# A change to a kernel

A Trainium2 kernel in raw Bass. Each change is traced through the code before it is run; then its result is given, and at the end why.

## The inputs

From the reference program:

~~~python
D_MODEL = 1024
BATCH = 1
SEQ = 1024
DEPTH = 1
DEC_BATCH = 8
DEC_SEQ = 1
PAST_LEN = 8192
PAGE_SIZE = 128
HGRN_HEADS = 4
HGRN_DK = 128
HGRN_DV = 128
HGRN_KEY_WIDTH = HGRN_HEADS * HGRN_DK
HGRN_VAL_WIDTH = HGRN_HEADS * HGRN_DV
CHUNK = 32
CONV_WIDTH = 512
CONV_K = 3
IN_WIDTH = 2 * HGRN_KEY_WIDTH + 2 * HGRN_VAL_WIDTH + 3 * CONV_WIDTH + 2 * D_MODEL
N_EXPERTS = 64
TOP_K = 8
N_GROUPS = 8
TOPK_GROUPS = 4
EXPERT_FF = 256
SHARED_FF = 256
ROUTED_SCALE = 2.5
MOE_BLOCK = 128
NORM_EPS = 1e-6
kernel_name = "hgrn2_shortconv_moe_adaln_decode_step"
_drawn_inputs = setup_inputs
def setup_inputs(seed: int = 0) -> dict:
    key = jax.random.key(seed)
    ks = jax.random.split(key, 32)
    nrm = lambda k, shape, scale: jax.random.normal(k, shape, jnp.float32) * scale
    D = D_MODEL
    return {
        "x_prompt": nrm(ks[0], (BATCH, SEQ, D), 1.0),
        "x_sample": nrm(ks[1], (DEC_BATCH, DEC_SEQ, D), 1.0),
        "state_hgrn": nrm(ks[2], (DEPTH, DEC_BATCH, HGRN_HEADS, HGRN_DK, HGRN_DV), 0.3),
        "state_conv": nrm(ks[3], (DEPTH, DEC_BATCH, CONV_K - 1, CONV_WIDTH), 1.0),
        "c_prompt": nrm(ks[4], (BATCH, D), 1.0),
        "c_sample": nrm(ks[5], (DEC_BATCH, D), 1.0),
        "w_ada": nrm(ks[6], (DEPTH, D, 6 * D), 0.5 * D ** -0.5),
        "b_ada": nrm(ks[7], (DEPTH, 6 * D), 0.02),
        "norm_mix_g": 1.0 + nrm(ks[8], (DEPTH, D), 0.02),
        "norm_ffn_g": 1.0 + nrm(ks[9], (DEPTH, D), 0.02),
        "w_in": nrm(ks[10], (DEPTH, D, IN_WIDTH), D ** -0.5),
        "lb_logits": nrm(ks[11], (DEPTH + 1, HGRN_KEY_WIDTH), 0.3),
        "hgrn_norm_g": 1.0 + nrm(ks[12], (DEPTH, HGRN_HEADS, HGRN_DV), 0.02),
        "conv_w": nrm(ks[13], (DEPTH, CONV_K, CONV_WIDTH), CONV_K ** -0.5),
        "conv_b": nrm(ks[14], (DEPTH, CONV_WIDTH), 0.02),
        "w_out_hgrn": nrm(ks[15], (DEPTH, HGRN_VAL_WIDTH, D), HGRN_VAL_WIDTH ** -0.5),
        "w_out_conv": nrm(ks[16], (DEPTH, CONV_WIDTH, D), CONV_WIDTH ** -0.5),
        "w_o": nrm(ks[17], (DEPTH, D, D), D ** -0.5),
        "w_router": nrm(ks[18], (DEPTH, D, N_EXPERTS), D ** -0.5),
        "router_bias": nrm(ks[19], (DEPTH, N_EXPERTS), 0.01),
        "w_exp_gate": nrm(ks[20], (DEPTH, N_EXPERTS, D, EXPERT_FF), D ** -0.5),
        "w_exp_up": nrm(ks[21], (DEPTH, N_EXPERTS, D, EXPERT_FF), D ** -0.5),
        "w_exp_down": nrm(ks[22], (DEPTH, N_EXPERTS, EXPERT_FF, D), EXPERT_FF ** -0.5),
        "w_sh_gate": nrm(ks[23], (DEPTH, D, SHARED_FF), D ** -0.5),
        "w_sh_up": nrm(ks[24], (DEPTH, D, SHARED_FF), D ** -0.5),
        "w_sh_down": nrm(ks[25], (DEPTH, SHARED_FF, D), SHARED_FF ** -0.5),
        "final_norm_g": 1.0 + nrm(ks[26], (D,), 0.02),
    }
def setup_inputs(seed=0):
    import zlib
    import numpy as np
    out = dict(_drawn_inputs(seed))
    spreads = {}
    factors = {'hgrn_norm_g': 6.661, 'conv_b': 5.257, 'final_norm_g': 2.766}
    for name, (base, spread) in spreads.items():
        noise = np.random.default_rng([zlib.crc32(name.encode()), seed]).standard_normal(out[name].shape)
        drawn = base * np.exp(spread * noise) if base else spread * noise
        out[name] = __import__('jax').numpy.asarray(drawn.astype(out[name].dtype))
    for name, factor in factors.items():
        out[name] = (out[name] * factor).astype(out[name].dtype)
    return out
~~~

## The kernel

This version passes the check below. Parts that the changes do not touch are left out, as marked.

~~~python
import math
from contextlib import ExitStack
import numpy as np
import concourse.bass as bass
from concourse import mybir
ALU = mybir.AluOpType
ACT = mybir.ActivationFunctionType
AX = mybir.AxisListType
F32 = mybir.dt.float32
F32R = mybir.dt.float32r
BF16 = mybir.dt.bfloat16
F16 = mybir.dt.float16
I32 = mybir.dt.int32
U32 = mybir.dt.uint32
P = 128
D = 1024
# ... lines 17 to 19 left out
TT = T + NS
TILES = T // P + 1
PIECE = TT // 3
# ... lines 23 to 30 left out
E = 64
EG = 8
FF = 256
TOPK, TOPG = 8, 4
SCALE = 2.5
EPS = 1e-6
ROW0 = 1
ROWS = ROW0 + TT
LAST_ROW = ROWS - 1
XW = D + E
ITEMS = 2 * E
GRP = E // EG
CROWS = 32
# ... lines 44 to 50 stand in the diff
COLUMNS = (4, 5, 6, 3, 0, 1, 2)
def rows_of(t):
    return P if t < TILES - 1 else NS
class Steps:
    def __init__(self, eng, sem):
        self.eng, self.sem, self.n, self.shift = eng, sem, 0, 0
    def run(self, ins):
        ins.then_inc(self.sem, 1)
        self.n += 1
    def settle(self):
        self.eng.wait_ge(self.sem, self.shift + self.n)
    def link(self, ins):
# ... lines 63 to 65 left out
        self.at, self.per = self.n, per
# ... lines 67 to 71 left out
def layer(nc, a, o):
    with ExitStack() as top:
        stages = [top.enter_context(ExitStack()), top.enter_context(ExitStack())]
        held, past = [], []
        def sem(name):
            held.append(stages[0].enter_context(nc.semaphore(name)))
            return held[-1]
# ... lines 79 to 86 left out
        def sb(name, shape, dt=F32, ctx=top, side=None):
            return ctx.enter_context(nc.sbuf_tensor(name, shape, dt, side=side))
        banks = [top.enter_context(nc.psum_tensor(f"bank{i}", [P, 512], F32)) for i in range(8)]
# ... lines 90 to 94 left out
        xe_d = nc.dram_tensor("xe_d", [ROWS, XW], F32).ap()
# ... lines 96 to 99 left out
        at = -(-nc.sbuf_base // 32) * 32
        hT = sb("hT", [P, KD, TT], ctx=trunk)
        hT_hi = nc.alloc_sbuf_tensor_at("hT_hi", [P, KD, TT], F32R, offset=at)
# ... lines 103 to 111 left out
        split = top.enter_context(ExitStack())
# ... lines 113 to 115 left out
        w_hi = [sb("w_hi0", [P, 2, KD, P], F32R, early, "right")]
        w_lo = [sb("w_lo0", [P, 2, KD, P], F32R, early, "right")]
# ... lines 118 to 126 left out
        with ExitStack() as c1:
# ... lines 128 to 151 left out
            with nc.Block() as block:
# ... lines 153 to 172 left out
                def _(pool):
# ... lines 174 to 181 left out
                    pool.tensor_copy(w_hi[0][:, 0], w_raw[:]).then_inc(w0_hi, 1)
                    pool.wait_ge(w0_hi, 1)
                    pool.tensor_tensor(w_lo[0][:, 0], w_raw[:], w_hi[0][:, 0], ALU.subtract).then_inc(w0_lo, 1)
                @block.scalar
                def _(act):
# ... lines 187 to 210 left out
                    for k in range(KD):
# ... lines 212 to 215 left out
                        act.activation(hT_hi[:, k, 0:T], hraw[:, k % 3, :], ACT.Copy).then_inc(hi_ok, 1)
# ... lines 217 to 219 left out
                        if k == 6:
                            act.wait_ge(smp_ok, 1)
                            act.activation(hT_hi[:, :, T:], hsmp[:], ACT.Copy).then_inc(smp_hi_ok, 1)
# ... lines 223 to 274 left out
                def _(dve):
# ... lines 276 to 290 left out
                    dve.sem_inc(par_T, 1)
# ... lines 292 to 295 left out
                    def shift_and_scale(half):
                        dve.wait_ge(modT_ps, half + 1)
                        turned = banks[6 + half][:].rearrange("p (k c) -> p k c", c=CROWS)[:, :, 0:NS + 1]
# ... lines 299 to 314 left out
                    def rest(k):
                        dve.wait_ge(hi_ok, k + 1)
                        dve.tensor_tensor(hT_lo[:, k, 0:T], hraw[:, k % 3, :], hT_hi[:, k, 0:T], ALU.subtract).then_inc(lo_ok, 1)
# ... lines 318 to 337 left out
                    dve.tensor_tensor(hT_lo[:, :, T:], hsmp[:], hT_hi[:, :, T:], ALU.subtract).then_inc(lo_ok, 1)
        with ExitStack() as c2:
# ... lines 340 to 343 left out
            with ExitStack() as c3:
# ... lines 345 to 347 left out
                gate_t = [nc.alloc_sbuf_tensor_at(f"gate{j}", [P, 2, TT], F32, offset=at3 + j * 2 * TT * 4) for j in range(2)]
                wo_t = [nc.alloc_sbuf_tensor_at(f"wo{j}", [P, 2, CH, P], F32, offset=at3 + 4 * TT * 4 + j * 2 * CH * P * 4)
# ... lines 350 to 352 left out
                with ExitStack() as c4:
                    next_stage()
                    project_in(nc, tidy, a, c4, sb, sem, banks, par, ident, w_in, hT_hi, hT_lo, qT, fT, gT, bT, vv, u_end, w_raw,
                               w_hi, w_lo, g_d, b_d, (O_LB, O_CW, O_CB))
# ... lines 357 to 360 left out
                def load_branch(sp, t, j):
                    for x in range(2):
                        sp.dma_start(wo_t[j][:, x], out_w[x][:, :, bass.ds(t * P, P)]).then_inc(w_ok[j], 16)
                        sp.dma_start(gate_t[j][:, x, :], gates_d[bass.ds(t + x * KD, 1)].rearrange(
# ... lines 365 to 367 left out
            split.close()
            w01 = [nc.alloc_sbuf_tensor_at(f"wo_first_{x}", [P, 2, D], F32R, offset=spilled + j * 2 * D * 4)
                   for j, x in enumerate(("hi", "lo"))]
# ... lines 371 to 377 left out
                  wo_t, gate_t, w_ok, load_branch, w01, w01_ok, mod_out)
        next_stage()
        output_and_norm(nc, tidy, a, sb, sem, banks, ident, eps, mod_d, x2_d, xe_d, x_rows, hT_hi, mT_lo, wo_raw, wo_in, w01, mod_out, hT)
        mix.close()
        with ExitStack() as c5:
            def far(name, shape, dt=F32):
                return sb(name, shape, dt, c5, "right")
            wdn = far("wexp_down", [P, RING, FF // P, D])
            wexp = far("wexp", [P, RING, 2, KD * FF])
            table = far("table", [1, ITEMS + AHEAD, 2], I32)
            starts = far("starts", [1, E], I32)
# ... lines 389 to 395 stand in the diff
            gat = [top.enter_context(nc.semaphore(f"gat{b}")) for b in range(RING)]
            routing(nc, tidy, a, sb, sem, banks, ident, hT, xe_d, acc_d, table, starts, total, lists, ix, xg, gat, wexp, wdn,
                    up_in, down_in)
            trunk.close()
            next_stage()
            experts(nc, tidy, a, sb, sem, banks, ident, xe_d, acc_d, table, starts, total, lists, ix, xg, gat, wexp, wdn, up_in,
                    down_in, o, eps, x2_d, mod_d)
def project_in(nc, tidy, a, ctx, sb, sem, banks, par, ident, w_in, hT_hi, hT_lo, qT, fT, gT, bT, vv, u_end, raw, w_hi, w_lo,
               g_d, b_d, offsets):
    O_LB, O_CW, O_CB = offsets
    cvT = sb("cvT", [P, CH, TT], ctx=ctx)
    w_hi = w_hi + [sb("w_hi1", [P, 2, KD, P], F32R, ctx)]
    w_lo = w_lo + [sb("w_lo1", [P, 2, KD, P], F32R, ctx)]
# ... lines 409 to 415 left out
    raw_in, hi_ok, w_ready, w_used = (sem(n) for n in "raw_in w_hi_ok w_ready w_used".split())
    passed = sem("w_passed")
    ps_full, ps_read = sem("proj_full"), sem("proj_read")
    cs_in, cT_ps, cT_ok, lb_ok, yb_ok, spilled_ok = (sem("pj_" + n) for n in "cs cT cTc lb yb spill".split())
# ... lines 420 to 425 left out
    with nc.Block() as block:
# ... lines 427 to 442 left out
        def _(pool):
            tidy(pool)
            pool.sem_inc(hi_ok, 1)
            for c in range(1, CH):
                pool.wait_ge(raw_in, 16 * c)
                pool.tensor_copy(w_hi[c // 2][:, c % 2], raw[:]).then_inc(hi_ok, 1)
            with pool.Fori(1, PASSES) as i:
                for c in range(CH):
                    pool.wait_ge(raw_in, i * (16 * CH) + 16 * c)
                    pool.wait_ge(w_used, i * CH + c + 1)
                    pool.sem_inc(passed, 1)
                    pool.tensor_copy(w_hi[c // 2][:, c % 2], raw[:]).then_inc(hi_ok, 1)
        @block.tensor
        def _(pe):
            pe.sem_inc(w_used, CH)
# ... lines 458 to 484 left out
            for j in range(2):
                pe.wait_ge(w_ready, 6 * CH + 2 * j + 2)
                for t in range(TILES):
# ... lines 488 to 491 left out
                    terms(banks[r % NB][0:m, 0:2 * P].rearrange("p (c n) -> p c n", n=P),
                          lambda k: hT_hi[:, k, toks], lambda k: hT_lo[:, k, toks],
                          lambda k: w_hi[j][:, :, k, :], lambda k: w_lo[j][:, :, k, :]).then_inc(ps_full, 1)
                used(2 * j + 1, 2)
        @block.scalar
        def _(act):
            act.sem_inc(ps_read, NB)
# ... lines 499 to 510 left out
            act.activation(cstT[:].rearrange("p c n -> p (c n)"), banks[6][:, 0:CH * 2 * NS], ACT.Copy).then_inc(cT_ok, 1)
# ... lines 512 to 517 left out
            for r in range(VPER):
# ... lines 519 to 521 left out
                act.activation(vv[0:m, t, j * 2 * P:(j + 1) * 2 * P], banks[r % NB][0:m, 0:2 * P],
                               ACT.Copy).then_inc(ps_read, 1)
        @block.vector
        def _(dve):
# ... lines 526 to 531 left out
            dve.sem_inc(lb_ok, 1)
            def rest(i, c):
                dve.wait_ge(hi_ok, i * CH + c + 1)
                dve.tensor_tensor(w_lo[c // 2][:, c % 2], raw[:], w_hi[c // 2][:, c % 2], ALU.subtract).then_inc(w_ready, 1)
# ... lines 536 to 557 left out
            dve.sem_inc(w_ready, 1)
# ... lines 559 to 574 left out
            for c in range(CH):
                short_conv(c)
                if c == CH - 1:
                    dve.sem_inc(yb_ok, 1)
# ... lines 579 to 586 left out
def token_mixers(nc, tidy, a, o, sb, sem, banks, par, ident, eps, w_in, gates_d, hT_hi, hT_lo, qT, fT, gT, bT, vv, u_end, raw, g_d,
                 b_d, spilled, O_HG, load_branch):
    GA = 7 * W
    with ExitStack() as ctx:
# ... lines 591 to 607 left out
        def load_gate(sp, tile):
            sp.wait_ge(wglo_ok, tile)
            sp.dma_start(raw[:], w_in[:, :, bass.ds(tile * P + GA, P)]).then_inc(wg_in, 16)
        def round_gate(pool, tile, j):
            pool.wait_ge(wg_in, tile * 16)
            pool.wait_ge(gate_ps, (tile - 1) * PIECES)
            pool.sem_inc(rounding, 1)
            pool.tensor_copy(wg_hi[j][:], raw[:]).then_inc(wghi_ok, 1)
        def rest_of_gate(dve, tile, j):
            dve.wait_ge(wghi_ok, tile + 1)
            dve.tensor_tensor(wg_lo[j][:], raw[:], wg_hi[j][:], ALU.subtract).then_inc(wglo_ok, 1)
        def take_gate(act, tile, n):
            act.wait_ge(gate_ps, tile * PIECES + n + 1)
            act.wait_ge(gate_free, tile * PIECES + n + 1)
            act.activation(gst[:, n, :], banks[7][:, 0:PIECE], ACT.Copy).then_inc(gate_read, 1)
        def store_gate(pool, tile):
# ... lines 624 to 627 left out
            for n in range(PIECES):
                pool.wait_ge(gate_out[n], tile * 16 + 16)
                pool.sem_inc(gate_free, 1)
# ... lines 631 to 652 left out
        S = away("S", [P, CPG + 1, W])
# ... lines 654 to 659 left out
        passed = sem("mk_passed")
# ... lines 661 to 667 left out
        def slot(b, j):
# ... lines 669 to 680 left out
        with nc.Block() as block:
            @block.gpsimd
            def _(pool):
# ... lines 684 to 699 left out
                pool.sem_inc(gate_read, 1)
                pool.sem_inc(gate_free, PIECES)
# ... lines 702 to 710 left out
            def _(act):
                act.activation(wg_hi[0][:], raw[:], ACT.Copy).then_inc(wghi_ok, 1)
# ... lines 713 to 721 left out
                def finish(g, b, ahead):
                    act.activation(vst[:], vv[:, bass.ds(g, 1), :].rearrange("p a n -> p (a n)"),
                                   ACT.Copy).then_inc(v_ok, 1)
                    act.wait_ge(kT_ps, g + 1)
                    act.activation(kendR[:], kT_b[:], ACT.Copy).then_inc(kR_ok, 1)
# ... lines 727 to 732 left out
                    act.activation(rows[:], o_b[:], ACT.Copy).then_inc(o_ok, 1)
                def turned(g):
                    act.wait_ge(turned_ps, g + 1)
                    act.activation(grp(qT, g), h3(kT_b[:]), ACT.Copy).then_inc(turned_ok, 1)
# ... lines 737 to 1022 left out
        both = sb("both", [P, 2, PIECE], ctx=ctx)
# ... lines 1024 to 1142 left out
def output_and_norm(nc, tidy, a, sb, sem, banks, ident, eps, mod_d, x2_d, xe_d, x_rows, m_hi, m_lo, wo_raw, wo_in, w01, mod_out, h2T):
    with ExitStack() as ctx:
        def tile(name, shape, dt=F32):
            return sb(name, shape, dt, ctx)
# ... lines 1147 to 1155 left out
        w_hi = tile("wo_hi", [P, KD - 2, D], F32R)
        w_lo = tile("wo_lo", [P, KD - 2, D], F32R)
# ... lines 1158 to 1166 left out
        whi_ok, cond_in, wlo_ok, mm, x2_ok, sq_ok, sd_ok, h2_ok, _, tp, ev, a_ok = (sem("s4" + n) for n in names)
# ... lines 1168 to 1287 left out
def routing(nc, tidy, a, sb, sem, banks, ident, hT, xe_d, acc_d, table, starts, total, lists, ix, xg, gat, wexp, wdn, up_in,
            down_in):
    with ExitStack() as ctx:
        def tile(name, shape, dt=F32):
            return sb(name, shape, dt, ctx)
# ... lines 1293 to 1295 left out
        sg = tile("sgs", [P, 2, PIECE])
# ... lines 1297 to 1337 left out
        (w_ok, rb_ok, lg_ps, sc_ok, mk_ok, pf_ps, _, cnt_ps, nb_ok, incl_ps, past_ok, tab_ps, wt_ok, const_ok, z_ok,
         g_ps, g_ok, u_ps, h_ok, d_ps, y_ok) = (sem("s5" + n) for n in names)
# ... lines 1340 to 1343 left out
        ix_ok, hot_ok, worth_ok, ids_ps = (sem("s5" + n) for n in "ix ho wo id".split())
        pieces = [(f, n) for f in range(FF // P) for n in range(PIECES)]
        FULL = TILES - 1
        with nc.Block() as block:
            @block.sync
            def _(sp):
                sp.dma_start(wr[:], a["w_router"].rearrange("l (p k) n -> p (l k) n", p=P)).then_inc(w_ok, 16)
                sp.dma_start(rb[:], a["router_bias"].to_broadcast([P, E])).then_inc(rb_ok, 16)
                sp.dma_start(wsh[:, :, 0:FF], a["w_sh_gate"].rearrange("l (p k) n -> p (l k) n", p=P)).then_inc(sh_in, 16)
                sp.dma_start(wsh[:, :, FF:], a["w_sh_up"].rearrange("l (p k) n -> p (l k) n", p=P)).then_inc(sh_in, 16)
                sp.dma_start(wsd[:], a["w_sh_down"].rearrange("l (k p) n -> p (l k) n", p=P)).then_inc(sh_in, 16)
                for e in range(2):
                    load_up(sp, a, wexp, expert_at(0, e), e, up_in[e])
                    if e:
                        sp.wait_ge(down_in, 32 * e)
                    load_down(sp, a, wdn, expert_at(0, e), e, down_in)
                sp.wait_ge(z_ok, 1)
                for c in range(2):
                    sp.dma_start(xe_d[0:ROW0, c * (XW // 2):(c + 1) * (XW // 2)], zero[0:ROW0, :]).then_inc(stored[2], 16)
                sp.wait_ge(wt_ok, 1)
                for t in range(TILES):
                    r = rows_of(t)
                    sp.dma_start(xe_d[ROW0 + t * P:ROW0 + t * P + r, D:], sel[0:r, t, :]).then_inc(stored[2], 16)
# ... lines 1367 to 1374 left out
            def _(pool):
# ... lines 1376 to 1399 left out
                for r, (f, n) in enumerate(pieces):
                    pool.wait_ge(g_ok, 2 * r + 2)
                    at = hs[:, f, n * PIECE:(n + 1) * PIECE]
                    pool.tensor_tensor(at, at, sg[:, r % 2, :], ALU.mult).then_inc(h_ok, 1)
                pool.wait_ge(stored[2], 16 * (TILES + 2))
                for b in range(2):
                    pool.wait_ge(ix_ok, b + 1)
                    pool.indirect_dma_start(out=xg[:, b, 0:XW], out_offset=None, in_=xe_d,
                                            in_offset=bass.IndirectOffsetOnAxis(ap=ix[b][:, 0:1], axis=0),
                                            bounds_check=LAST_ROW, oob_is_err=False).then_inc(gat[b], 16)
            CONST = 11
            @block.tensor
            def _(pe):
# ... lines 1413 to 1470 left out
                pe.wait_ge(h_ok, len(pieces))
# ... lines 1472 to 1481 left out
            def _(act):
# ... lines 1483 to 1487 left out
                act.activation(sc[:, 0:5, :].rearrange("p t e -> p (t e)"), banks[4][:, 0:5 * E], ACT.Copy).then_inc(sc_ok, 1)
                act.activation(sc[:, 5:FULL, :].rearrange("p t e -> p (t e)"), banks[5][:, 0:3 * E], ACT.Copy).then_inc(sc_ok, 1)
                act.activation(sc[0:NS, FULL, :], banks[5][0:NS, 3 * E:4 * E], ACT.Copy).then_inc(sc_ok, 1)
                def shared_gate(r, f, n):
                    act.wait_ge(g_ps, r + 1)
                    if r >= 2:
                        act.wait_ge(h_ok, r - 1)
                    act.activation(sg[:, r % 2, :], banks[2][:, 0:PIECE], ACT.Silu).then_inc(g_ok, 1)
                    act.activation(hs[:, f, n * PIECE:(n + 1) * PIECE], banks[3][:, 0:PIECE], ACT.Copy).then_inc(g_ok, 1)
                def tokens_of(t):
# ... lines 1498 to 1501 left out
                    act.activation(worth[0:r, t % 2], hot[0:r, t % 2, 1], ACT.Copy, scale=tokp[0:r, t:t + 1]).then_inc(worth_ok, 1)
# ... lines 1503 to 1512 left out
                for t in range(TILES):
# ... lines 1514 to 1516 left out
                    for half in range(2):
                        act.wait_ge(d_ps, 2 * t + half + 1)
                        act.activation(ysh[0:r, t % 2, half * 512:(half + 1) * 512], banks[2 + half][0:r, :],
                                       ACT.Copy).then_inc(y_ok, 1)
            @block.vector
            def _(dve):
# ... lines 1523 to 1570 left out
                dve.sem_inc(wt_ok, 1)
# ... lines 1572 to 1577 left out
                dve.sem_inc(nb_ok, 1)
# ... lines 1579 to 1602 left out
                dve.tensor_scalar(past[:], iota[0:E, 0:ITEMS + AHEAD], nb[:, 2:3], None, ALU.is_ge).then_inc(past_ok, 1)
# ... lines 1604 to 1616 left out
                n = ITEMS + AHEAD
# ... lines 1618 to 1620 left out
                s.run(dve.tensor_copy(lists[:, ITEMS:], idle[:].to_broadcast([P, AHEAD])))
# ... lines 1622 to 1627 left out
                for b in range(RING):
                    dve.tensor_copy(ix[b][:], lists[:, b:b + 1]).then_inc(ix_ok, 1)
def expert_at(part, g):
    return part + g * GRP
def load_up(eng, a, wexp, e, slot, landed):
    for half in range(2):
        for x, name in enumerate(("w_exp_gate", "w_exp_up")):
            eng.dma_start(wexp[:, slot, x, half * D:(half + 1) * D],
                          a[name][0, bass.ds(e, 1)].rearrange("e (p k) n -> p (e k n)", p=P)[:, half * D:(half + 1) * D]
                          ).then_inc(landed, 16)
def kept_tile(wexp, t):
    return wexp[:, t // 4].rearrange("p g n -> p (g n)")[:, t % 4 * D:(t % 4 + 1) * D]
def load_down(eng, a, wdn, e, slot, landed):
    for f in range(FF // P):
        eng.dma_start(wdn[:, slot, f],
                      a["w_exp_down"][0, bass.ds(e, 1)].rearrange("e (p f) n -> p (e f) n", p=P)[:, f]).then_inc(landed, 16)
def experts(nc, tidy, a, sb, sem, banks, ident, xe_d, acc_d, table, starts, total, lists, ix, xg, gat, wexp, wdn, up_in, down_in,
            o, eps, x2_d, mod_d):
# ... lines 1646 to 1652 stand in the diff
        w_hi = tile("wexp_hi", [P, 2, 2, KD * FF], F32R)
# ... lines 1654 to 1668 stand in the diff
            return eng.value_load(table[0:1, bass.ds(i, 1), field:field + 1].rearrange("a b c -> a (b c)"),
                                  min_val=0, max_val=top)
        def blocks(eng, body):
            with eng.Fori(0, ITEMS // SPAN) as span:
                with eng.If(entry(eng, span * SPAN, 0, E) < E):
                    with eng.Fori(0, SPAN // RING) as part:
                        for q in range(RING):
                            i = span * SPAN + part * RING + q
                            with eng.If(entry(eng, i, 0, E) < E):
                                body(i, q)
                            eng.nop()
                    eng.nop()
                eng.nop()
# ... lines 1682 to 1687 stand in the diff
            @block.sync
            def _(sp):
                def blocks_to(e):
                    return sp.value_load(starts[0:1, bass.ds(e, 1)], min_val=1, max_val=ITEMS)
                def landed_up(slot, round_):
                    sp.wait_ge(up_in[slot], 64 * round_ + 64)
                    sp.sem_inc(up_ok, 1)
                def next_up(part, g):
                    at, slot = part * EG + g, g % RING
                    sp.wait_ge(wlo_ok, blocks_to(at - 3) * 2)
                    load_up(sp, a, wexp, expert_at(part, g), slot, up_in[slot])
                def next_down(part, g):
                    at, slot = part * EG + g, g % RING
# ... lines 1701 to 1706 stand in the diff
                for e in range(2, RING):
                    load_up(sp, a, wexp, expert_at(0, e), e, up_in[e])
                    sp.wait_ge(down_in, 32 * e)
                    load_down(sp, a, wdn, expert_at(0, e), e, down_in)
                for e in range(2, RING):
                    landed_up(e, 0)
                for j in range(RING, EG):
                    next_up(0, j)
                    if j > RING:
                        landed_up(j - 1 - RING, 1)
                next_down(0, RING)
                with sp.Fori(1, GRP) as part:
# ... lines 1719 to 1727 left out
                    next_down(GRP - 1, g)
                for slot in range(2):
                    sp.wait_ge(wlo_ok, blocks_to(E - 3 + slot) * 2)
                    for t in range(4 * slot, 4 * slot + 4):
                        sp.dma_start(kept_tile(wexp, t), x2_d[t * P:(t + 1) * P, :]).then_inc(kept_in, 16)
                sp.wait_ge(wlo_ok, blocks_to(E - 1) * 2)
                sp.dma_start(kept_tile(wexp, TILES - 1)[0:NS, :], x2_d[T:, :]).then_inc(kept_in, 16)
                sp.dma_start(kept_tile(wexp, TILES), mod_d[NS:NS + 1, 5 * D:].to_broadcast([P, D])).then_inc(kept_in, 16)
                sp.dma_start(kept_tile(wexp, TILES + 1)[0:NS, :], mod_d[0:NS, 5 * D:]).then_inc(kept_in, 16)
                sp.dma_start(kept_tile(wexp, TILES + 2), a["final_norm_g"].rearrange("(a n) -> a n", a=1).to_broadcast([P, D])
                             ).then_inc(kept_in, 16)
# ... lines 1739 to 1745 stand in the diff
                sp.wait_ge(dn_ps, n)
                sp.sem_inc(ended, 1)
                sp.wait_ge(added, 16 * n + 32)
                sp.sem_inc(ended, 1)
# ... lines 1750 to 1759 stand in the diff
                    pool.dma_start(acc_d[0:ROW0, c * (D // 2):(c + 1) * (D // 2)].rearrange("t (j n) -> t j n", j=2),
# ... lines 1761 to 1779 stand in the diff
                    pool.wait_ge(added, 16 * i + 32)
                    pool.sem_inc(passed, 1)
                    pool.indirect_dma_start(out=acc_d, out_offset=bass.IndirectOffsetOnAxis(ap=ixs[b][:, 0:1], axis=0),
                                            in_=ob[:, b, :], in_offset=None, bounds_check=LAST_ROW, oob_is_err=False,
                                            compute_op=ALU.add).then_inc(added, 16)
                blocks(pool, block_of)
                n = blocks_done(pool)
                pool.wait_ge(added, 16 * n + 32)
                for q in range(RING):
                    pool.wait_ge(gat[q], 16 * ((n + AHEAD + RING - 1 - q) // RING))
            @block.tensor
            def _(pe):
                def turn(j, q, here):
                    pe.wait_ge(gat[q], here)
# ... lines 1794 to 1800 stand in the diff
                    pe.wait_ge(xlo_ok, 2 * j + 2)
                    pe.wait_ge(wlo_ok, 2 * j + 2)
                    for k in range(KD):
                        for n, (stat, mov) in enumerate(((x_hi, w_hi), (x_hi, w_lo), (x_lo, w_hi))):
                            last = pe.matmul(banks[0][:].rearrange("p (g n) -> p g n", g=2), stat[:, b, k, :],
                                             mov[:, b, :, k * FF:(k + 1) * FF], start=(k == 0 and n == 0),
                                             stop=(k == KD - 1 and n == 2))
                    last.then_inc(gu_ps, 1)
                pe.sem_inc(ob_ok, 2)
                turn(0, 0, 16)
                turn(1, 1, 16)
                up(0, 0)
                def block_of(i, q):
                    b = q % 2
                    e = entry(pe, i, 1, E - 1)
                    pe.wait_ge(h_ok, i + 1)
                    for f in range(FF // P):
                        last = pe.transpose(banks[3][:, f * P:(f + 1) * P], hh[:].rearrange("p (n f) -> p f n", f=FF // P)[:, f, :], ident[:])
                    last.then_inc(h_tp, 1)
# ... lines 1820 to 1837 stand in the diff
            @block.scalar
            def _(act):
                def take(j, b):
                    act.wait_ge(x_tp, j + 1)
# ... lines 1842 to 1854 stand in the diff
                take(0, 0)
                round_weights(0, 0)
                take(1, 1)
# ... lines 1858 to 1870 stand in the diff
                    for half in range(2):
                        act.activation(ob[:, b, 512 * half:512 * half + 512], banks[4 + half][:], ACT.Copy,
                                       scale=wcol[:, q:q + 1]).then_inc(ob_ok, 1)
                blocks(act, block_of)
                last.scalar(act)
            @block.vector
            def _(dve):
                def take(j, b):
                    for half in range(2):
                        at = slice(4 * half, 4 * half + 4)
                        dve.wait_ge(xhi_ok, 2 * j + half + 1)
                        dve.tensor_tensor(x_lo[:, b, at, :].rearrange("p k n -> p (k n)"), banks[1 + half][:],
                                          x_hi[:, b, at, :].rearrange("p k n -> p (k n)"), ALU.subtract).then_inc(xlo_ok, 1)
# ... lines 1884 to 1896 stand in the diff
                def to_gather(j, q):
                    dve.tensor_copy(ix[q][:], lists[:, bass.ds(j, 1)]).then_inc(ix_ok, 1)
                def to_add(j, b):
                    dve.tensor_copy(ixs[b][:], lists[:, bass.ds(j, 1)]).then_inc(ixs_ok, 1)
# ... lines 1901 to 1919 stand in the diff
                    dve.wait_ge(added, 16 * i + 16)
                    dve.sem_inc(passed, 1)
# ... lines 1922 to 1928 stand in the diff
                last.vector(dve)
class Final:
    BY_DVE = (4, TILES - 1)
    BY_PE = tuple(range(4)) + tuple(range(5, TILES - 1))
    LEAD = 3
    def __init__(self, nc, a, o, sem, banks, ident, eps, wexp, acc_d, kept_in, at):
        def tile(name, shape):
            nonlocal at
            where, at = at, at + -(-math.prod(shape[1:]) // 8) * 32
            return nc.alloc_sbuf_tensor_at(name, shape, F32, offset=where)
        self.banks, self.ident, self.eps, self.wexp, self.acc_d = banks, ident, eps, wexp, acc_d
# ... lines 1940 to 1946 left out
        self.g2, self.g2s, self.fg = (kept_tile(wexp, TILES + j) for j in range(3))
        (self.prod_ok, self.sum_ps, self.sum_ok, self.half_ok, self.bias_ok, self.sq_ok, self.sd_ok, self.inv_ok, self.y_ok) = (
            sem("s7" + n) for n in "prod sps sum half bias sq sd inv y".split())
# ... lines 1950 to 1954 left out
    def xx(self, t):
        return kept_tile(self.wexp, t)[0:rows_of(t), :]
# ... lines 1957 to 1984 left out
    def scalar(self, act):
        ssq, sqj, bias = self.ssq, self.sqj, self.bias
        for t in range(TILES):
            r = rows_of(t)
            if t in self.BY_DVE:
                act.wait_ge(self.sum_ok, self.BY_DVE.index(t) + 1)
                act.activation(sqj[0:r, :], self.aa[0:r, t, :], ACT.Square, accum_out=ssq[0:r, t, 1:2]).then_inc(self.sq_ok, 1)
                added = self.eps[0:r, 0:1]
            else:
# ... lines 1994 to 2001 left out
                added = bias[0:r, t:t + 1]
            act.wait_ge(self.sq_ok, t + 1)
            act.activation(self.sd[0:r, t:t + 1], ssq[0:r, t, 1:2], ACT.Sqrt, scale=1.0 / D, bias=added).then_inc(self.sd_ok, 1)
# ... lines 2005 to 2055 left out
~~~

## The check

Each version is built for the chip and then run in the instruction-level simulator with its race detector on. The run must end, and the outputs must be finite and agree with the reference within bounds. A version can fail by a data race, a semaphore race, a deadlock, NaN or inf, wrong values, a read of memory that it has not written, or a refusal by the build. The simulator fills memory that was never written with NaN and refuses most reads of bytes that still belong to an earlier tile.

## Change 1, to the kernel above

~~~diff
--- before.py
+++ after.py
@@ -44,7 +44,8 @@
 NADA = 6 * D // 512
 FIRST = 4
 SPAN = 8
-AHEAD = 6
+AHEAD = 4
+ROOMS = 2
 RING = 4
 NEG = -1e30
 WHOLE = 12582912.0
@@ -389,7 +390,7 @@
             total = far("total", [1, 1], I32)
             lists = far("lists", [P, ITEMS + AHEAD], U32)
             ix = [far(f"ix{b}", [P, 1], U32) for b in range(RING)]
-            xg = nc.alloc_sbuf_tensor_at("xg", [P, RING, XW], F32, offset=at)
+            xg = nc.alloc_sbuf_tensor_at("xg", [P, ROOMS, XW], F32, offset=at)
             next_stage()
             up_in = [top.enter_context(nc.semaphore(f"up_in{i}")) for i in range(RING)]
             down_in = top.enter_context(nc.semaphore("down_in"))
@@ -1646,7 +1647,7 @@
     with ExitStack() as ctx:
         def tile(name, shape, dt=F32):
             return sb(name, shape, dt, ctx)
-        tile("xg_room", [P, RING, XW])
+        tile("xg_room", [P, ROOMS, XW])
         x_hi = tile("x_hi", [P, 2, KD, P], F32R)
         x_lo = tile("x_lo", [P, 2, KD, P], F32R)
         w_at = -(-nc.sbuf_base // 32) * 32
@@ -1654,15 +1655,19 @@
         w_lo = tile("wexp_lo", [P, 2, 2, KD * FF], F32R)
         assert nc.sbuf_base == w_at + 4 * 2 * KD * FF * 4
         sg = tile("sg", [P, FF])
-        hh = tile("hh", [P, FF])
-        hT = tile("hTe", [P, FF // P, P])
+        hh = sg
+        h0_hi = tile("hTe_hi", [P, P], F32R)
+        h0_lo = tile("hTe_lo", [P, P], F32R)
+        h1 = tile("hTe_1", [P, P])
+        d0_hi = tile("down_hi", [P, D], F32R)
+        d0_lo = tile("down_lo", [P, D], F32R)
         ob = tile("ob", [P, 2, D])
         wcol = tile("wcol", [P, RING])
         none = tile("none", [ROW0, D // 4])
         ixs = [tile(f"ixs{b}", [P, 1], U32) for b in range(2)]
-        names = "ix ixs tp xhi xlo wc whi wlo gu sg h hp hT dn ob scat wu wd pad".split()
-        (ix_ok, ixs_ok, x_tp, xhi_ok, xlo_ok, wc_ok, whi_ok, wlo_ok, gu_ps, sg_ok, h_ok, h_tp, hT_ok, dn_ps, ob_ok, added,
-         up_ok, _, pad_ok) = (sem("s6" + n) for n in names)
+        names = "ix ixs tp xhi xlo wc whi wlo gu sg h hp h0hi h0lo h1 dhi dlo d0 dn ob scat wu pad".split()
+        (ix_ok, ixs_ok, x_tp, xhi_ok, xlo_ok, wc_ok, whi_ok, wlo_ok, gu_ps, sg_ok, h_ok, h_tp, h0hi_ok, h0lo_ok, h1_ok, dhi_ok,
+         dlo_ok, d0_ps, dn_ps, ob_ok, added, up_ok, pad_ok) = (sem("s6" + n) for n in names)
         passed = sem("s6passed")
         kept_in, ended = sem("s6kept"), sem("s6ended")
         def entry(eng, i, field, top):
@@ -1682,6 +1687,8 @@
         def blocks_done(eng):
             return eng.value_load(total[0:1, 0:1], min_val=E, max_val=ITEMS)
         last = Final(nc, a, o, sem, banks, ident, eps, wexp, acc_d, kept_in, w_at)
+        def down_first(e):
+            return wdn[:, bass.ds(e & (RING - 1), 1), 0, :].rearrange("p a n -> p (a n)")
         def gathered(i, q, ahead):
             return (i - q) * 4 + 16 * ((q + ahead) // RING + 1)
         with nc.Block() as block:
@@ -1701,6 +1708,7 @@
                     before = blocks_to(at - 3)
                     sp.wait_ge(down_in, 32 * at)
                     sp.wait_ge(dn_ps, before)
+                    sp.wait_ge(dlo_ok, before)
                     load_down(sp, a, wdn, expert_at(part, g), slot, down_in)
                 landed_up(0, 0)
                 landed_up(1, 0)
@@ -1739,7 +1747,7 @@
                 sp.wait_ge(down_in, 32 * E)
                 sp.wait_ge(kept_in, 16 * (TILES + 3))
                 n = blocks_done(sp)
-                sp.wait_ge(wlo_ok, n * 2 + 6)
+                sp.wait_ge(wlo_ok, n * 2 + 5)
                 sp.sem_inc(ended, 1)
                 sp.wait_ge(gu_ps, n + 1)
                 sp.sem_inc(ended, 1)
@@ -1750,10 +1758,6 @@
                 last.sync(sp)
             @block.gpsimd
             def _(pool):
-                for q in range(2, RING):
-                    pool.indirect_dma_start(out=xg[:, q, 0:XW], out_offset=None, in_=xe_d,
-                                            in_offset=bass.IndirectOffsetOnAxis(ap=ix[q][:, 0:1], axis=0),
-                                            bounds_check=LAST_ROW, oob_is_err=False).then_inc(gat[q], 16)
                 pool.memset(none[:], 0.0).then_inc(pad_ok, 1)
                 pool.wait_ge(pad_ok, 1)
                 for c in range(2):
@@ -1761,19 +1765,19 @@
                                    none[:].unsqueeze(1).to_broadcast([ROW0, 2, D // 4])).then_inc(added, 16)
                 tidy(pool)
                 def gather(j, q):
-                    pool.wait_ge(ix_ok, j - (RING - 1))
-                    pool.sem_inc(passed, 1)
-                    pool.indirect_dma_start(out=xg[:, q, 0:XW], out_offset=None, in_=xe_d,
+                    pool.indirect_dma_start(out=xg[:, q % ROOMS, 0:XW], out_offset=None, in_=xe_d,
                                             in_offset=bass.IndirectOffsetOnAxis(ap=ix[q][:, 0:1], axis=0),
                                             bounds_check=LAST_ROW, oob_is_err=False).then_inc(gat[q], 16)
-                for j in range(RING, AHEAD):
-                    pool.wait_ge(x_tp, j - (RING - 1))
-                    pool.wait_ge(wc_ok, j - (RING - 1))
-                    gather(j, j % RING)
+                for j in range(ROOMS, AHEAD):
+                    pool.wait_ge(x_tp, j - 1)
+                    pool.wait_ge(wc_ok, j - 1)
+                    gather(j, j)
                 def block_of(i, q):
                     b = q % 2
                     pool.wait_ge(x_tp, i + 3)
                     pool.wait_ge(wc_ok, i + 3)
+                    pool.wait_ge(ix_ok, i + 1)
+                    pool.sem_inc(passed, 1)
                     gather(i + AHEAD, (q + AHEAD) % RING)
                     pool.wait_ge(ob_ok, 2 * i + 4)
                     pool.wait_ge(ixs_ok, i + 1)
@@ -1794,7 +1798,7 @@
                     if j is not 0:
                         pe.wait_ge(xlo_ok, 2 * j)
                     for k in range(KD):
-                        last = pe.transpose(banks[1 + k // 4][:, (k % 4) * P:(k % 4 + 1) * P], xg[:, q, k * P:(k + 1) * P],
+                        last = pe.transpose(banks[1 + k // 4][:, (k % 4) * P:(k % 4 + 1) * P], xg[:, q % ROOMS, k * P:(k + 1) * P],
                                             ident[:])
                     last.then_inc(x_tp, 1)
                 def up(j, b):
@@ -1820,18 +1824,24 @@
                     turn(i + 2, (q + 2) % RING, gathered(i, q, 2))
                     up(i + 1, 1 - b)
                     slot = e & (RING - 1)
-                    pe.wait_ge(hT_ok, i + 1)
                     pe.wait_ge(ob_ok, 2 * i + 2)
+                    pe.wait_ge(h0lo_ok, i + 1)
+                    pe.wait_ge(dlo_ok, i + 1)
+                    for half in range(2):
+                        for n, (stat, mov) in enumerate(((h0_hi, d0_hi), (h0_hi, d0_lo), (h0_lo, d0_hi))):
+                            last = pe.matmul(banks[4 + half][:], stat[:], mov[:, half * 512:half * 512 + 512], start=(n == 0),
+                                             stop=False)
+                    last.then_inc(d0_ps, 1)
+                    pe.wait_ge(h1_ok, i + 1)
                     pe.wait_ge(down_in, e * 32 + 32)
                     for half in range(2):
-                        for f in range(FF // P):
-                            last = pe.matmul(banks[4 + half][:], hT[:, f, :],
-                                             wdn[:, bass.ds(slot, 1), f, half * 512:half * 512 + 512].rearrange("p a n -> p (a n)"),
-                                             start=(f == 0), stop=(f == FF // P - 1))
+                        last = pe.matmul(banks[4 + half][:], h1[:],
+                                         wdn[:, bass.ds(slot, 1), 1, half * 512:half * 512 + 512].rearrange("p a n -> p (a n)"),
+                                         start=False, stop=True)
                     last.then_inc(dn_ps, 1)
                 blocks(pe, block_of)
                 n = blocks_done(pe)
-                pe.wait_ge(wlo_ok, n * 2 + 6)
+                pe.wait_ge(wlo_ok, n * 2 + 5)
                 pe.wait_ge(ob_ok, n * 2 + 2)
                 pe.wait_ge(kept_in, 16 * (TILES + 3))
                 last.tensor(pe)
@@ -1842,13 +1852,22 @@
                     for half in range(2):
                         act.activation(x_hi[:, b, 4 * half:4 * half + 4, :].rearrange("p k n -> p (k n)"),
                                        banks[1 + half][:], ACT.Copy).then_inc(xhi_ok, 1)
-                def round_weights(j, b):
+                def round_weights(j, b, amid=None):
                     e = entry(act, j, 1, E - 1)
                     act.wait_ge(up_ok, e + 1)
                     for g in range(2):
+                        if g and amid:
+                            amid()
                         act.activation(w_hi[:, b, g, :],
                                        wexp[:, bass.ds(e & (RING - 1), 1), g, :].rearrange("p a n -> p (a n)"),
                                        ACT.Copy).then_inc(whi_ok, 1)
+                def round_down(j):
+                    e = entry(act, j, 1, E - 1)
+                    act.wait_ge(down_in, e * 32 + 32)
+                    if j is not 0:
+                        act.wait_ge(d0_ps, j)
+                    act.sem_inc(passed, 1)
+                    act.activation(d0_hi[:], down_first(e), ACT.Copy).then_inc(dhi_ok, 1)
                 def gate(j):
                     act.wait_ge(gu_ps, j + 1)
                     act.activation(sg[:], banks[0][:, 0:FF], ACT.Silu).then_inc(sg_ok, 1)
@@ -1858,13 +1877,15 @@
                 round_weights(1, 1)
                 gate(0)
                 round_weights(2, 0)
+                round_down(0)
                 def block_of(i, q):
                     b = q % 2
                     act.wait_ge(h_tp, i + 1)
-                    act.activation(hT[:].rearrange("p f n -> p (f n)"), banks[3][:, 0:FF], ACT.Copy).then_inc(hT_ok, 1)
+                    act.activation(h1[:], banks[3][:, P:FF], ACT.Copy).then_inc(h1_ok, 1)
+                    act.activation(h0_hi[:], banks[3][:, 0:P], ACT.Copy).then_inc(h0hi_ok, 1)
                     take(i + 2, b)
                     gate(i + 1)
-                    round_weights(i + 3, 1 - b)
+                    round_weights(i + 3, 1 - b, lambda: round_down(i + 1))
                     act.wait_ge(dn_ps, i + 1)
                     act.wait_ge(wc_ok, i + 1)
                     act.wait_ge(ixs_ok, i + 1)
@@ -1884,13 +1905,18 @@
                 def weight(e, q, here):
                     dve.wait_ge(gat[q], here)
                     dve.sem_inc(passed, 1)
-                    dve.tensor_copy(wcol[:, q:q + 1], xg[:, q, bass.ds(e + D, 1)]).then_inc(wc_ok, 1)
-                def rest_of_weights(e, j, b):
-                    for g in range(2):
-                        dve.wait_ge(whi_ok, 2 * j + g + 1)
-                        dve.tensor_tensor(w_lo[:, b, g, :],
-                                          wexp[:, bass.ds(e & (RING - 1), 1), g, :].rearrange("p a n -> p (a n)"),
-                                          w_hi[:, b, g, :], ALU.subtract).then_inc(wlo_ok, 1)
+                    dve.tensor_copy(wcol[:, q:q + 1], xg[:, q % ROOMS, bass.ds(e + D, 1)]).then_inc(wc_ok, 1)
+                def rest_of_weights(e, j, b, g):
+                    dve.wait_ge(whi_ok, 2 * j + g + 1)
+                    dve.tensor_tensor(w_lo[:, b, g, :],
+                                      wexp[:, bass.ds(e & (RING - 1), 1), g, :].rearrange("p a n -> p (a n)"),
+                                      w_hi[:, b, g, :], ALU.subtract).then_inc(wlo_ok, 1)
+                def rest_of_down(e, j):
+                    dve.wait_ge(dhi_ok, j + 1)
+                    dve.tensor_tensor(d0_lo[:], down_first(e), d0_hi[:], ALU.subtract).then_inc(dlo_ok, 1)
+                def turned(j):
+                    dve.wait_ge(h0hi_ok, j + 1)
+                    dve.tensor_tensor(h0_lo[:], banks[3][:, 0:P], h0_hi[:], ALU.subtract).then_inc(h0lo_ok, 1)
                 def gate(j):
                     dve.wait_ge(sg_ok, j + 1)
                     dve.tensor_tensor(hh[:], sg[:], banks[0][:, FF:], ALU.mult).then_inc(h_ok, 1)
@@ -1901,19 +1927,22 @@
                 e = entry(dve, 0, 1, E - 1)
                 weight(e, 0, 16)
                 take(0, 0)
-                to_gather(4, 0)
-                rest_of_weights(e, 0, 0)
+                for g in range(2):
+                    rest_of_weights(e, 0, 0, g)
                 e = entry(dve, 1, 1, E - 1)
                 weight(e, 1, 16)
                 take(1, 1)
-                to_gather(5, 1)
-                rest_of_weights(e, 1, 1)
+                for g in range(2):
+                    rest_of_weights(e, 1, 1, g)
                 gate(0)
                 e = entry(dve, 2, 1, E - 1)
                 weight(e, 2, 16)
-                rest_of_weights(e, 2, 0)
+                rest_of_weights(e, 2, 0, 0)
+                rest_of_down(entry(dve, 0, 1, E - 1), 0)
                 def block_of(i, q):
                     b = q % 2
+                    rest_of_weights(entry(dve, i + 2, 1, E - 1), i + 2, b, 1)
+                    turned(i)
                     take(i + 2, b)
                     to_gather(i + AHEAD, (q + AHEAD) % RING)
                     gate(i + 1)
@@ -1922,7 +1951,8 @@
                     to_add(i, b)
                     e = entry(dve, i + 3, 1, E - 1)
                     weight(e, (q + 3) % RING, gathered(i, q, 3))
-                    rest_of_weights(e, i + 3, 1 - b)
+                    rest_of_weights(e, i + 3, 1 - b, 0)
+                    rest_of_down(entry(dve, i + 1, 1, E - 1), i + 1)
                 dve.wait_ge(added, 32)
                 blocks(dve, block_of)
                 dve.wait_ge(kept_in, 16 * (TILES + 3))
~~~

### Trace

1. Hunks in order.
- Constants: `AHEAD` 6→4, new `ROOMS = 2`.
- `xg` and `xg_room` go from 4 rooms to 2.
- Tiles: `hh = sg`; `hT` becomes `h0_hi`, `h0_lo`, `h1`; new `d0_hi`, `d0_lo` [P, D] F32R.
- Semaphores: `hT_ok` goes, six are added, the unused one goes.
- `down_first(e)` views `wdn` with f=0.
- SP: `next_down` also waits on `dlo_ok`; the end wait is `wlo_ok` 2n+5.
- Pool: the gathers of items 2 and 3 move into a loop with waits; `gather` loses its `ix_ok` wait, which moves to `block_of`.
- PE: `turn` reads room `q % ROOMS`; the down product becomes three F32R terms for f=0 and an FP32 term for f=1, in banks 4 and 5.
- Act: `round_down`, called between the two halves of `round_weights`; `h1` and `h0_hi` from bank 3.
- DVE: `rest_of_weights` is split by g; new `rest_of_down` and `turned`; fewer preliminary `to_gather` calls.

2. Names and space. The names string has 23 entries and the tuple has 23 targets, in the same order (`h0hi h0lo h1 dhi dlo d0`). Rooms give back 2·1088·4 = 8704 bytes and `hh` 1024. The h tiles grow from 1024 to 1536 and `d0_*` add 8192. The net is −1024 bytes. `xg_room` is 8704 = 272·32 bytes, so alignment at `w_at` is kept. Rooms 0 and 1 of `xg` keep the addresses that `routing` fills.

3. Table ends. The last possible i is 127. `to_gather(i + 4)` reads column 131 of 132, and `entry(i + 3)` reads 130. Both are inside.

4. Rooms. Is item j+2 gathered over item j too early? `gather(2, 2)` follows `x_tp` 1 and `wc_ok` 1, so turn 0 and weight 0 are done. Item 3 follows 2 and 2. In block i, item i+4 shares its room with i+2; `x_tp` i+3 and `wc_ok` i+3 cover turn i+2 and weight i+2. Both readers are covered.

5. Is `ix[q]` rewritten under a live gather? `to_gather(i+4, q)` rewrites the index of item i, and DVE already waited on `gat[q]` in `weight` for item i (before the loop for 0, 1 and 2, in block i−3 otherwise). Pool needs `ix_ok` i+1, and DVE makes one increment per block starting at block 0. ix[2] and ix[3] were written in the routing block.

6. Gather counts. Item 4 raises `gat[0]` to 32; `gathered(1, 1, 3)` = 0+16·2 = 32. At i=6, q=2, ahead 3 it is 16+32 = 48, and item 9 is the third on `gat[1]`. The end wait uses n+4 items, which equals the number issued. Item j+4 is issued only after weight and turn j+2, so no earlier waiter can be met by its increments.

7. Cycle test for gathers. Turn i+2 in PE block i needs gather i+2, issued in Pool block i−2 (or before the loop), which needs `x_tp` i+1, a turn of PE block i−2. Weight i+3 in DVE block i needs Pool block i−1, which needs turn i+1 of PE block i−1 and `ix_ok` i of DVE block i−1. All lead backwards.

8. `hh = sg`. Can the Silu of item i+1 land before the transpose of item i has read? Act block i begins with `act.wait_ge(h_tp, i + 1)`, before `gate(i + 1)`. DVE multiplies in place after `sg_ok`. Same access pattern in and out, so this is ordered.

9. Bank 3. PE writes it for item i and raises `h_tp`. Act reads `h1`, then `h0_hi`; DVE reads after `h0hi_ok`, and since ScalarE is strict FIFO both Act reads precede it. The next PE write comes in block i+1, and PE block i waited on `h0lo_ok` i+1 and `h1_ok` i+1. No two engines meet in the bank.

10. Overwrites of the split operands. `d0_hi` for item i+1 follows `d0_ps` i+1, which PE raises after reading `d0_hi`, `d0_lo`, `h0_hi` and `h0_lo` of item i, having waited on `dlo_ok` and `h0lo_ok`. `d0_lo` follows `dhi_ok`. In block i+1 Act writes `h0_hi` after that same wait; `h0_lo` follows `h0hi_ok`. `h1` of item i+1 follows Act's `dn_ps` i+1 in block i. All closed.

11. Product. F32R pairs meet only F32R, and both low parts are written through F32R tiles. DVE takes one PSUM input at most. Bank 4 gets start at n=0, bank 5 likewise; the Trainium skill's page on PSUM says `first_mm` clears only its own bank, so the `h1` term without start adds onto the f=0 sum. Even hidden columns (`p (n f) -> p f n`, f=0) meet `wdn` f=0 rows, odd meet f=1. `ob_ok` 2i+2 holds back overwriting of banks 4 and 5 before Act's reads.

12. `wlo_ok` order. Before the loop: 2+2+1 = 5. Block i adds g=1 of item i+2 and g=0 of i+3. After n blocks it is 2n+5, equal to both changed waits. `up(i + 1)` needs 2i+4; at its start DVE block i−1 reaches 5+2(i−1)+1 = 2i+4. For i=0, 5 is enough.

13. Deadlock through Act. `round_down(i + 1)` waits on `d0_ps` i+1. PE needs `h0lo_ok` i+1, from DVE `turned(i)`. DVE block i first waits on `whi_ok` 2i+6, which Act made in block i−1 (at i=0 before the loop). Then `turned(i)` needs `h0hi_ok` i+1, made early in Act block i. `dlo_ok` i+1 comes from DVE block i−1. PE's `turn` and `up` are before d0 and need only block i−1 values. No cycle.

14. Down loads now needed one block earlier. For the first item of expert k Act waits in block B_k−1. By the printed prologue, down 4 is loaded behind `next_up(0, 7)`, which needs `wlo_ok` 2·B_4, reached at the top of DVE block B_4−3. That is two blocks ahead. The loop body for later experts is left out.

15. `wdn` reuse. `sp.wait_ge(dlo_ok, before)` covers DVE, and Act through `dhi_ok`; `dn_ps` covers PE. Closed.

16. Tail. Act's last `w_hi` write (`whi_ok` 2n+6) no longer has a DVE reader, so `wlo_ok` 2n+5 does not cover it. Does a final load overwrite this area early? Act then writes `ob` (to 2n+2); the last scatter waits on that, and SP waits on `added` 16n+32. ScalarE order puts the `w_hi` write before. PE waits on `ob_ok` 2n+2 too. The DVE and SP lines of `Final` are left out, but its printed gates sit behind these.

17. `wcol[:, q+3]` is rewritten after DVE `gate(i + 1)`, whose `sg_ok` comes from Act block i, after the read of item i−1 in block i−1. Closed.

18. Weighing. No fault was met. The riskiest new access is the g=1 `w_hi` write of the last block under the final tiles, closed on the SP side by `sp.wait_ge(added, 16 * n + 32)`. What remains is in unseen lines and in the registers that extra `value_load` calls take. The forecast is a pass.

Verdict before the run: it passes the check (chance of passing: 80 in 100).

### Result

The version passed the check. It also gave the right result on a Trainium2 chip.

## Why change 1 passed

A near version failed with a data race:

~~~text
PsumBankConflict: PSUM bank conflict (core 0): DVE READ(bank3) and the earlier Activation READ(bank3) both use PSUM bank 3, partitions 0-31, and nothing orders them: the earlier instruction is Activation instruction #393 and engine DVE is only synchronized with Activation instructions through #392.
Prior Instruction I-8687 : ACT Activation out=[dt.float32@hTe_1_set:[[128, 128], [1, 128]]] in=[dt.float32@bank3_set+128:[[512, 128], [1, 128]], 0, 1, 0] func=ActivationFunctionType.Copy  update:S[s6h1]++1
[cut]
~~~

From that version to this one:

~~~diff
--- before.py
+++ after.py
@@ -1882,6 +1882,6 @@
                     b = q % 2
                     act.wait_ge(h_tp, i + 1)
+                    act.activation(h1[:], banks[3][:, P:FF], ACT.Copy).then_inc(h1_ok, 1)
                     act.activation(h0_hi[:], banks[3][:, 0:P], ACT.Copy).then_inc(h0hi_ok, 1)
-                    act.activation(h1[:], banks[3][:, P:FF], ACT.Copy).then_inc(h1_ok, 1)
                     take(i + 2, b)
                     gate(i + 1)
~~~

The change most easily breaks in bank 3. It gives the bank two reading engines: Act copies `banks[3][:, P:FF]` to `h1` and `banks[3][:, 0:P]` to `h0_hi`, and the new DVE `turned` reads `banks[3][:, 0:P]`.

The only semaphore between them is `dve.wait_ge(h0hi_ok, j + 1)`. It covers both Act reads because the `h1` copy is issued before the `h0_hi` copy, and the skill page on PSUM calls the ScalarE queue strict FIFO.

The near version issued `h1` second. Its message names the pair: DVE READ(bank3) against Activation #393, the copy to `hTe_1` that raises `s6h1`, with DVE synchronized only through #392, likely the `h0_hi` copy. The columns are disjoint and both accesses are reads. The rule that decides is that two engines may not access one bank and quadrant at once, reads included. The message and the skill page agree on it.

The next PE write of bank 3 is held back by `pe.wait_ge(h0lo_ok, i + 1)` and `pe.wait_ge(h1_ok, i + 1)`. Elsewhere the two rooms are guarded by `x_tp` and `wc_ok`, and `d0_hi` by `act.wait_ge(d0_ps, j)`.

The trace in hindsight. The forecast was right. Step 9 decided it: "Act reads `h1`, then `h0_hi`; DVE reads after `h0hi_ok`" is the order whose reversal failed in the near version.



Recounted: 23 names, a net of −1024 bytes, 48 for item 9 on `gat[1]`, and `wlo_ok` 5 before the loop and 2n+5 after it.

Step 18 put the largest risk at the last `w_hi` write, while the run beside this one points to step 9. Step 14 left the later experts' loads to lines left out, and step 16 left part of `Final` there. The simulator pass settles both for the tested input, along with the doubt about registers. The chip run separately gave the right result.

To carry over. When a change gives a PSUM bank and quadrant a second reading engine, check that what it waits on covers the first engine's last read there, as a semaphore raised by that read or by a later compute instruction of that engine does, even where the columns are disjoint.
